# A change to a kernel

A Trainium2 kernel in raw Bass. Each change is traced through the code before it is run; then its result is given, and at the end why.

## The inputs

From the reference program:

~~~python
D_MODEL = 1024
BATCH = 1
SEQ = 256
DEPTH = 2
N_A = DEPTH // 2
N_B = DEPTH - N_A
POOL_WINDOWS = (2, 4, 8, 16)
POOL_GROUP = D_MODEL // len(POOL_WINDOWS)
N_HEADS = 16
HEAD_DIM = 64
N_KV_GROUPS = 4
HEADS_PER_GROUP = N_HEADS // N_KV_GROUPS
CMP_STRIDE = 16
CMP_LEN = 2 * CMP_STRIDE
CMP_HIDDEN = 128
SLC_BLOCK = 64
N_SELECT = 16
WINDOW = 512
Q_BLOCK = 64
N_BRANCH = 3
ROPE_THETA = 500000.0
ROT_DIM = HEAD_DIM // 4
D_FF = 2816
CONV_W = 3
PLE_DIM = 256
EPS = 1e-6
NEG = -1e30
FORCE_SCORE = 1e4
GRID_W = 64
CTX_LEN = 256
N_MOD = 6
SSD_HEADS = 16
SSD_HEAD_DIM = 64
SSD_INNER = SSD_HEADS * SSD_HEAD_DIM
SSD_GROUPS = 4
SSD_STATE = 128
SSD_CONV = 5
SSD_CHUNK = 128
SSD_BC = SSD_GROUPS * SSD_STATE
SSD_CONV_DIM = SSD_INNER + 2 * SSD_BC
SSD_STATE_COLS = SSD_CONV_DIM + 2 * SSD_HEADS
CF_CH = 1024
CF_KERNEL = 31
AB_IN = SSD_INNER + SSD_STATE_COLS + 2 * CF_CH
AB_OUT = SSD_INNER + CF_CH
HG_HEADS = 8
HG_DK = 128
HG_DV = D_MODEL // HG_HEADS
HG_KEY = HG_HEADS * HG_DK
def setup_inputs(seed=0):
    out = dict(first_inputs(seed))
    for name, value in second_inputs(seed + 1).items():
        if name != "x":
            out[name + "_2"] = value
    return out
def setup_inputs(seed=0):
    import zlib
    import numpy as np
    out = dict(_drawn_inputs(seed))
    spreads = {}
    factors = {'cmp_pos_k': 4.206,
     'cf_dw_b_2': 3.074,
     'cf_ln_b_2': 3.688,
     'hg_lb_2': 19.452,
     'norm_kv': 2.987,
     'ssd_conv_b_2': 3.086}
    for name, (base, spread) in spreads.items():
        noise = np.random.default_rng([zlib.crc32(name.encode()), seed]).standard_normal(out[name].shape)
        drawn = base * np.exp(spread * noise) if base else spread * noise
        out[name] = jnp.asarray(drawn.astype(out[name].dtype))
    for name, factor in factors.items():
        out[name] = (out[name] * factor).astype(out[name].dtype)
    return out
~~~

## The kernel

This version passes the check below. Parts that the changes do not touch are left out, as marked.

~~~python
from contextlib import ExitStack, contextmanager
import numpy as np
import concourse.bass as bass
from concourse import mybir
F32 = mybir.dt.float32
F32R = mybir.dt.float32r
BF16 = mybir.dt.bfloat16
I32 = mybir.dt.int32
U32 = mybir.dt.uint32
ALU = mybir.AluOpType
ACT = mybir.ActivationFunctionType
AX = mybir.AxisListType
P = 128
D = 1024
KD = D // P
T = 256
T2 = 2 * T
# ... lines 18 to 34 left out
def stage_semaphores(nc, stage, *names):
    sems = [nc.alloc_semaphore(f"{stage}_{n}") for n in names]
    yield sems
    nc.clear_and_free_semaphores(sems)
    nc.all_engine_barrier(sem_only=True)
class Kit:
# ... lines 41 to 45 left out
        self.ps = ctx.enter_context(nc.psum_tensor("ps", [P, 8, 512], F32))
        self.landed = [ctx.enter_context(nc.semaphore(f"slot_landed{i}")) for i in range(RING)]
    def sb(self, name, shape, dtype=F32):
        return self.ctx.enter_context(self.nc.sbuf_tensor(name, shape, dtype))
    def take(self, n):
        first = self.next_slot
        self.next_slot += n
        return first
# ... lines 54 to 56 left out
    def refill(self, sp, first, count, used, per=1, mult=1, base=0):
# ... lines 58 to 72 left out
    def slot(self, pe, n, i=0):
        at = n % RING
        pe.wait_ge(self.landed[at], 16 * (n // RING + 1) + i * 16)
        return self.ring[:, at]
# ... lines 77 to 89 left out
    squared, summed, rooted, _ = sems
# ... lines 91 to 95 left out
    squared, summed, _, _ = sems
    for t in range(KD):
        pe.wait_ge(squared, t + 1)
        mm = pe.matmul(k.ps[:, NORM_BANK, 0:n], k.ones[:, :], k.sq[:, t, 0:n], start=(t == 0), stop=(t == KD - 1))
    mm.then_inc(summed, 1)
def norm_vector(k, dve, sems, x, h, gain, n):
    _, _, rooted, normed = sems
# ... lines 103 to 110 left out
    k.ones = k.sb("ones", [P, P])
    k.ident = k.sb("ident", [P, P])
    k.eps = k.sb("eps", [P, 1])
    k.sq = k.sb("sq", [P, KD, T2])
    k.root = k.sb("root", [P, T2])
# ... lines 116 to 119 left out
        def _(sp):
            for to, of in loads:
                sp.dma_start(to, of).then_inc(loaded, 16)
            k.prefill(sp)
            sp.wait_ge(loaded, 16 * len(loads))
        @block.gpsimd
        def _(pool):
            pool.memset(k.ones[:, :], 1.0)
            pool.memset(k.eps[:, :], EPS)
            pool.memset(k.ident[:, :], 0.0).then_inc(cleared, 1)
            pool.wait_ge(cleared, 1)
            pool.affine_select(out=k.ident[:, :], in_=k.ident[:, :], compare_op=ALU.not_equal, fill=1.0,
                               base=0, pattern=[[-1, P]], channel_multiplier=1)
def pool_mixer(k, x, gain, scale, rcount_in):
    nc = k.nc
    first = k.take(2)
# ... lines 136 to 145 left out
            def _(sp):
                sp.dma_start(rcount[:, :, :], rcount_in).then_inc(loaded, 16)
                k.refill(sp, first, 2, mixed, mult=4)
            @block.scalar
            def _(act):
                norm_scalar(k, act, norm, x, T)
# ... lines 152 to 187 left out
def product_of_parts(pe, out, w, x, start, stop):
    (w_hi, w_lo), (x_hi, x_lo) = w, x
    pe.matmul(out, w_hi, x_hi, start=start, stop=False)
    pe.matmul(out, w_hi, x_lo, start=False, stop=False)
    return pe.matmul(out, w_lo, x_hi, start=False, stop=stop)
# ... lines 193 to 195 left out
    first = k.take(2 * (KF + DOWN_PAIRS))
    YB = 2
    WB = 2
    with ExitStack() as local:
        def sb(nm, shape, dtype=F32):
            return local.enter_context(nc.sbuf_tensor(f"{name}_{nm}", shape, dtype))
        h_hi = sb("h_hi", [P, KD, T], F32R)
        h_lo = sb("h_lo", [P, KD, T], F32R)
        hid = sb("hid", [P, 2, KF, T], F32R)
        y = k.h[:, 0:2 * YB, T:T2].rearrange("p (b h) t -> p b h t", h=2)
        w_hi = sb("w_hi", [P, WB, 2, TILES, P], F32R)
        w_lo = sb("w_lo", [P, WB, 2, TILES, P], F32R)
# ... lines 208 to 213 left out
            def _(sp):
                k.refill(sp, first, 2 * (KF + DOWN_PAIRS), w_split, per=2)
            def matmul(pe, out, q, half, t, xt, start, stop):
                w = (w_hi[:, q % WB, half, t, :], w_lo[:, q % WB, half, t, :])
                return product_of_parts(pe, out, w, xt, start, stop)
# ... lines 219 to 247 left out
                def split(q, j, i, ring_rounds):
                    act.wait_ge(used, q + 1)
                    for half in range(2):
                        w = k.slot(act, first + 2 * j + half, ring_rounds)
                        act.copy(w_hi[:, j % WB, half], w).then_inc(w_rounded, 1)
# ... lines 253 to 275 left out
                def split(q, j, i, ring_rounds):
                    for half in range(2):
                        dve.wait_ge(w_rounded, 2 * q + half + 1)
                        tt = dve.tensor_tensor(w_lo[:, j % WB, half], k.ring[:, (first + 2 * j + half) % RING], w_hi[:, j % WB, half],
                                               ALU.subtract)
                    tt.then_inc(w_split, 1)
# ... lines 282 to 317 left out
        gate = local.enter_context(nc.sbuf_tensor(f"{name}_gate", [P, 2, T], F32))
# ... lines 319 to 322 left out
            def _(sp):
                sp.dma_start(pt[:, :, :], p_in).then_inc(loaded, 16)
                k.refill(sp, proj_slots, 2, projected, mult=4)
                k.refill(sp, gate_slots, KD, product)
# ... lines 327 to 364 left out
def nsa(k, x, gain_kv, gain_q, pos, rope, gate_w_in, cmp_w1_in, cmp_small_in, masks_in, modulated):
    nc = k.nc
    first, o_slots = k.take(20), k.take(KD * (1 + MOD_PER))
# ... lines 368 to 371 left out
    local = ExitStack()
    with local:
        def sb(name, shape, dtype=F32):
            return local.enter_context(nc.sbuf_tensor(name, shape, dtype))
        qn = sb("qn", [P, PAIRS, T])
        attn = qn
        with ExitStack() as tmp:
            def tb(name, shape, dtype=F32):
                return tmp.enter_context(nc.sbuf_tensor(name, shape, dtype))
# ... lines 381 to 441 left out
                def _(sp):
                    for to, of in ((posf[:, :], pos), (small[:, :], cmp_small_in), (masks[:, :], masks_in),
                                   (gate_w[:, :, :], gate_w_in)):
                        sp.dma_start(to, of).then_inc(loaded, 16)
                    sp.wait_ge(norm[1], 1)
                    sp.dma_start(w1[:, :, :, :], cmp_w1_in).then_inc(w1_loaded, 16)
                    k.refill(sp, first, NK + NV + PAIRS, used)
# ... lines 449 to 815 left out
def linear_residual(k, name, first, inp, n, x, x_cols, modulated):
    nc = k.nc
    cond, bias, mods, weights, gains = modulated
    BANKS, MOD_BANK, TURN_BANK = 6, 6, 7
    with nc.sbuf_tensor(f"{name}_cond", [P, KD, MOD_CG], F32) as padded, nc.sbuf_tensor(f"{name}_rows", [P, MOD_RUN], F32) as rows, \
            stage_semaphores(nc, name, "product", "added", "mod_ready", "mod_used", "mod_taken", "mod_turned") as sems, \
            nc.Block(name=name, no_gpsimd_drain=True) as block:
        product, added, mod_ready, mod_used, mod_taken, mod_turned = sems
        PER = 1 + MOD_PER
        @block.sync
        def _(sp):
            for m in range(KD):
                for i in range(PER):
                    at = first + m * PER + i
                    if i < 2:
                        sp.wait_ge(mod_used if i else product, m + 1)
                    sp.dma_start(k.ring[:, at % RING], k.weights[at + RING]).then_inc(k.landed[at % RING], 16)
        @block.scalar
        def _(act):
            act.activation(padded[:, :, 0:2], cond, ACT.Silu).then_inc(mod_ready, 1)
            act.wait_ge(mod_used, KD)
            act.copy(rows[:, :], k.ps[:, MOD_BANK, :]).then_inc(mod_taken, 1)
# ... lines 838 to 854 left out
        def _(dve):
            dve.memset(padded[:, :, 2:], 0.0).then_inc(mod_ready, 1)
            for m in range(KD):
                dve.wait_ge(product, m + 1)
                dve.tensor_tensor(x[:, m, x_cols], k.ps[:, m % BANKS, 0:n], x[:, m, x_cols], ALU.add).then_inc(added, 1)
            dve.wait_ge(mod_turned, 1)
            mod_keep(k, dve, 0, TURN_BANK, bias, mods, weights, gains)
# ... lines 862 to 896 left out
    at = {}
    def put(name, arr):
        at[name] = (sum(c.shape[1] for c in cl), arr.shape[1])
# ... lines 900 to 946 left out
TT = T2 // P
SH, SP_, SG, SN = 16, 64, 4, 128
SREP = SH // SG
XBC = (SH * SP_ + 2 * SG * SN) // P
XS_TILES = SH * SP_ // P
SCONV, CFK = 5, 31
GRID = 64
ROWS = T // GRID
GH, GC = 8, 64
# ... lines 956 to 966 left out
        def _(act):
            norm_scalar(k, act, norm, x, T)
        @block.tensor
        def _(pe):
            norm_tensor(k, pe, norm, T)
        @block.vector
        def _(dve):
            norm_vector(k, dve, norm, x, x, gain, T)
MOD_CG, MOD_RUN = 32, 512
MOD_PER = P // MOD_CG * MOD_RUN // D
# ... lines 977 to 982 left out
        at = j * MOD_RUN
        if at % D == 0:
            of = w(at // D)
        mm = pe.matmul(k.ps[j * MOD_CG:(j + 1) * MOD_CG, bank, :], padded[:, t, :], of[:, at % D:at % D + MOD_RUN],
                       start=(t == 0), stop=(t == KD - 1))
# ... lines 988 to 990 left out
        mm = pe.transpose(k.ps[:, bank, q * P:(q + 1) * P], rows[:, q * P:(q + 1) * P], k.ident[:, :])
# ... lines 992 to 998 left out
        last = dve.tensor_tensor(mods[:, layer, tiles, :], of, b, ALU.add)
    for which, scale in ((0, 1), (1, 4)):
# ... lines 1001 to 1040 left out
def mod_norm_high(k, act, shift, made, h_hi, rounded, by_column=False):
# ... lines 1042 to 1046 left out
def mod_norm_split(k, dve, norm, x, gain, shift, made, rounded, h_hi, h_lo, h_split, by_column=False):
# ... lines 1048 to 1062 left out
def even_in(k, x, col, gain, shift, zs, xbc, dt, cond, padded, mod_bias, mods, weights, gains):
# ... lines 1064 to 1072 left out
    HALF = TILES // 2
# ... lines 1074 to 1078 left out
    with ExitStack() as local:
        def sb(name, shape, dtype=F32):
            return local.enter_context(nc.sbuf_tensor(f"even_{name}", shape, dtype))
        WB = 3
        h_hi = sb("h_hi", [P, KD, T2], F32R)
        h_lo = sb("h_lo", [P, KD, T2], F32R)
        w_hi = sb("w_hi", [P, WB, HALF, P], F32R)
        w_lo = sb("w_lo", [P, WB, HALF, P], F32R)
        raw = sb("dt_raw", [P, 2, TT * 32])
        scaled = (k.root, k.rstd)
        with stage_semaphores(nc, "even_in", *NORM_SEMS, "made", "rounded", "h_split", "used", "w_rounded", "w_split",
# ... lines 1090 to 1094 left out
            BANKS = 4
# ... lines 1096 to 1254 left out
                def split(g):
                    if g < 2 * NM:
                        n, half = divmod(g, 2)
                        dve.wait_ge(w_rounded, g + 1)
                        dve.tensor_tensor(w_lo[:, g % WB], k.ring[:, at_slot[n] % RING, half * HALF:(half + 1) * HALF, :],
                                          w_hi[:, g % WB], ALU.subtract).then_inc(w_split, 1)
# ... lines 1261 to 1340 left out
def ssd(k, col, tri, dt, zs, xbc):
# ... lines 1342 to 1344 left out
    states = spare[:, TT * SG * SN:].rearrange("p (d f) -> p d f", d=2)
# ... lines 1346 to 1348 left out
    with ExitStack() as local:
        def sb(name, shape, dtype=F32):
            return local.enter_context(nc.sbuf_tensor(name, shape, dtype))
# ... lines 1352 to 1393 left out
            def _(pool):
                pool.memset(ac_t[:, :, :].bitcast(F32), 0.0)
                pool.tensor_copy(ident_b[:, :], k.ident[:, :])
                pool.drain()
                pool.sem_inc(cleared, 1)
# ... lines 1399 to 1450 left out
        with stage_semaphores(nc, "ssd", "rows", "expd", "mixed", "summed", "added", "xdt_made", "xw_made", "faded") as sems, \
# ... lines 1452 to 1535 left out
            def _(dve):
                def spread(i):
                    s, d, c, _ = units[i * SG]
                    if i >= 2:
                        dve.wait_ge(summed, (i - 1) * SG)
                    dve.tensor_tensor(heads(xdt[:, i % 2, :]), heads(xs_tok[:, c, :]),
                                      dt4[:, c, d, :].unsqueeze(2).broadcast_to([P, SH, SP_]), ALU.mult).then_inc(xdt_made, 1)
# ... lines 1543 to 1562 left out
                def gate(u):
# ... lines 1564 to 1579 left out
def even_out(k, x, col, zs, cf, gate):
    nc = k.nc
    first = k.take(2 * KD)
    gain, ln_g, ln_b = col("ssd_norm_g"), col("ln_g"), col("ln_b")
    part, c_root = zs[:, 0:2, :], zs[:, 2, :]
    HALF, WB, BANKS, NS = TILES // 2, 3, 4, 2 * KD
    Z_BANK, MEAN_BANK, C_BANK = 7, 6, 5
    with ExitStack() as local:
        def sb(name, shape, dtype=F32):
            return local.enter_context(nc.sbuf_tensor(f"even_out_{name}", shape, dtype))
        zs_hi, zs_lo = sb("zs_hi", [P, KD, T2], F32R), sb("zs_lo", [P, KD, T2], F32R)
        cf_hi, cf_lo = sb("cf_hi", [P, KD, T2], F32R), sb("cf_lo", [P, KD, T2], F32R)
        w_hi = sb("w_hi", [P, WB, HALF, P], F32R)
        w_lo = sb("w_lo", [P, WB, HALF, P], F32R)
        with stage_semaphores(nc, "even_out", "w_rounded", "w_split", "used", "z_squared", "z_rounded", "z_split", "z_summed",
# ... lines 1595 to 1599 left out
            def _(sp):
                k.refill(sp, first, NS, w_split, mult=2)
# ... lines 1602 to 1677 left out
            def _(dve):
                def split(g):
                    if g < 2 * NS:
                        n, half = divmod(g, 2)
                        dve.wait_ge(w_rounded, g + 1)
                        dve.tensor_tensor(w_lo[:, g % WB], k.ring[:, (first + n) % RING, half * HALF:(half + 1) * HALF, :],
                                          w_hi[:, g % WB], ALU.subtract).then_inc(w_split, 1)
# ... lines 1685 to 1687 left out
                def take_product(n):
# ... lines 1689 to 1695 left out
                    for s in range(SEGS):
                        xs = x[:, m, s * T:(s + 1) * T]
                        last = dve.scalar_tensor_tensor(xs, of[:, s * T:(s + 1) * T], gate[:, m, s:s + 1], xs, ALU.mult, ALU.add)
# ... lines 1699 to 1735 left out
def moe(k, x, segs, gain, shift, gate, router_w, router_b, slot_number, tok_number, hbm, name):
# ... lines 1737 to 1739 left out
    first = k.take(EXPERTS * RING)
    rows_hbm, y_hbm = hbm
    with ExitStack() as local:
        def sb(nm, shape, dtype=F32):
            return local.enter_context(nc.sbuf_tensor(f"{name}_{nm}", shape, dtype))
# ... lines 1745 to 1751 left out
        with nc.sbuf_tensor(f"{name}_token_rows", [P, tt_n, D], F32) as rows:
# ... lines 1753 to 1758 left out
def moe_route(k, x, segs, gain, shift, router_w, router_b, name, n, tt_n, comb, place, chosen, late, most, rows, rows_hbm):
# ... lines 1760 to 1762 left out
    with ExitStack() as local:
        def sb(nm, shape, dtype=F32):
            return local.enter_context(nc.sbuf_tensor(f"{name}_{nm}", shape, dtype))
# ... lines 1766 to 1770 left out
        with stage_semaphores(nc, f"{name}_route", *NORM_SEMS, "made", "ready", "routed", "scored", "picked", "placed",
                              "turned", "kept", "rows_stored") as sems, nc.Block(name=f"{name}_route", no_gpsimd_drain=True) as block:
            norm, (made, ready, routed, scored, picked, placed, turned, kept, rows_stored) = sems[:4], sems[4:]
            UNITS, BANKS = 2 * tt_n, 4
            @block.sync
            def _(sp):
                for tt in range(tt_n):
                    sp.wait_ge(kept, 2 * tt + 2)
                    sp.dma_start(rows_hbm[tt * P:(tt + 1) * P, :], rows[:, tt, :]).then_inc(rows_stored, 16)
                sp.wait_ge(rows_stored, 16 * tt_n)
# ... lines 1781 to 1879 left out
def moe_experts(k, name, tt_n, first, comb, place, chosen, pick, share, slot_number, tok_number, rows_hbm, y_hbm):
    nc = k.nc
    GU = KD
    with ExitStack() as local:
        def sb(nm, shape, dtype=F32):
            return local.enter_context(nc.sbuf_tensor(f"{name}_{nm}", shape, dtype))
        WB = 4
        w_hi = sb("w_hi", [P, WB, 2, 512], F32R)
        w_lo = sb("w_lo", [P, WB, 2, 512], F32R)
# ... lines 1889 to 1900 left out
        with stage_semaphores(nc, f"{name}_experts", "tok_made", "selected", "idx_summed", "idx_made", "got_even", "got_odd",
# ... lines 1902 to 1951 left out
            def _(pe):
# ... lines 1953 to 1964 left out
                def slot(e, j, own_parts, bank, is_first, is_last):
# ... lines 1966 to 2012 left out
            def _(act):
                def split(e, *steps):
                    for j in steps:
                        act.wait_ge(used, step(e, j) + 1)
                        act.copy(w_hi[:, j % WB].rearrange("p h f -> p (h f)"),
                                 k.slot(act, first + GU + j, e).rearrange("p a f -> p (a f)")).then_inc(w_rounded, 1)
# ... lines 2019 to 2022 left out
                def gate(e, upto):
# ... lines 2024 to 2060 left out
            def _(dve):
# ... lines 2062 to 2068 left out
                def split(e, *steps):
                    for j in steps:
                        dve.wait_ge(w_rounded, step(e, j) + 1)
                        dve.tensor_tensor(w_lo[:, j % WB].rearrange("p h f -> p (h f)"),
                                          k.ring[:, (first + GU + j) % RING].rearrange("p a f -> p (a f)"),
                                          w_hi[:, j % WB].rearrange("p h f -> p (h f)"), ALU.subtract).then_inc(w_split, 1)
                def split_own(e, half):
                    dve.wait_ge(own_rounded, e * 2 + half + 1)
                    part = slice(half * 4, (half + 1) * 4)
# ... lines 2078 to 2154 left out
def moe_combine(k, x, segs, gate, name, tt_n, pick, share, rows, y_hbm):
# ... lines 2156 to 2158 left out
    with stage_semaphores(nc, f"{name}_combine", "scaled", "mixed", "turned", *[f"got{t}" for t in range(tt_n)]) as sems, \
            nc.Block(name=f"{name}_combine", no_gpsimd_drain=True) as block:
        (scaled, mixed, turned), got = sems[:3], sems[3:]
        @block.gpsimd
        def _(pool):
            for tt in range(tt_n):
                for c, to in enumerate((rows, other)):
                    pool.indirect_dma_start(out=to[:, tt, :], out_offset=None, in_=y_hbm,
                                            in_offset=bass.IndirectOffsetOnAxis(ap=pick[:, c, tt:tt + 1], axis=0)
                                            ).then_inc(got[tt], 16)
        @block.scalar
        def _(act):
            for tt in range(tt_n):
                act.wait_ge(got[tt], 32)
                act.mul(rows[:, tt, :], rows[:, tt, :], share[:, 0, tt:tt + 1]).then_inc(scaled, 1)
# ... lines 2174 to 2183 left out
        def _(dve):
            for j, s in enumerate(segs):
# ... lines 2186 to 2190 left out
                for m in range(KD):
                    xs = x[:, m, s * T:(s + 1) * T]
                    dve.scalar_tensor_tensor(xs, k.ps[:, j * 4 + m // 2, m % 2 * T:(m % 2 + 1) * T], gate[:, m, s:s + 1], xs,
                                             ALU.mult, ALU.add)
def moe_late(k, x, segs, gate, name, n, tt_n, first, late, fullest):
    nc = k.nc
    with ExitStack() as local:
        def sb(nm, shape):
            return local.enter_context(nc.sbuf_tensor(f"{name}_{nm}", shape, F32))
# ... lines 2200 to 2203 left out
        with stage_semaphores(nc, name, "read", "spread", "diag_made", "product", "gated", "hidden", "down", "added"
                              ) as sems, nc.Block(name=name, no_gpsimd_drain=True) as block:
            read, spread, diag_made, product, gated, hidden, down, added = sems
# ... lines 2207 to 2246 left out
            def _(act):
                with act.If(fullest > P):
                    with act.Fori(0, EXPERTS) as e:
                        for m in range(KE):
                            act.wait_ge(product, e * KE + m + 1)
                            act.wait_ge(hidden, e * KE + m + 1)
                            act.activation(act_g[:, m % 2, :], k.ps[:, m % 2, 0:n], ACT.Silu).then_inc(gated, 1)
            @block.vector
            def _(dve):
                with dve.If(fullest > P):
                    dve.sem_inc(hidden, PRE)
                    dve.sem_inc(added, PRE)
                    with dve.Fori(0, EXPERTS) as ex:
# ... lines 2260 to 2262 left out
                        for m in range(KE):
# ... lines 2264 to 2266 left out
                            if m == 0:
                                dve.wait_ge(spread, ex + 1)
                            dve.tensor_tensor(hid[:, m, :], act_g[:, m % 2, :], k.ps[:, 6, 0:n], ALU.mult).then_inc(hidden, 1)
                        for m in range(KD):
                            dve.wait_ge(down, ex * KD + m + 1 + KD)
                            for j, s in enumerate(segs):
                                xs = x[:, m, s * T:(s + 1) * T]
                                ad = dve.scalar_tensor_tensor(xs, k.ps[:, 4 + m % 2, j * T:(j + 1) * T], gate[:, m, s:s + 1], xs,
                                                              ALU.mult, ALU.add)
# ... lines 2276 to 2282 stand in the diff
            return outer.enter_context(nc.sbuf_tensor(name, shape, dtype))
        q = sb("hg_q", [P, GH, T])
        sg = x[:, :, 0:T]
        o = q
        lb_in = col("hg_lb")
        with ExitStack() as local:
# ... lines 2289 to 2295 stand in the diff
            kx = spare[:, 2:6, :].rearrange("p (s d) t -> p s d t", s=2)
            ket = spare[:, 6:8, :].rearrange("p d (a k) -> p d a k", a=TT)
            gs = (k.root, k.rstd)
            h_hi = tb("hg_h_hi", [P, KD, T2], F32R)
            h_lo = tb("hg_h_lo", [P, KD, T2], F32R)
            w_hi = tb("hg_w_hi", [P, WB, TILES, P], F32R)
            w_lo = tb("hg_w_lo", [P, WB, TILES, P], F32R)
            lb = tb("hg_lbs", [P, 3, GH])
            logs = tb("hg_logs", [P, 2, T2])
            qs = tb("hg_qs", [P, 2, 2, T])
            rin = tb("hg_rin", [P, 2, 3, T])
            rel = tb("hg_rel", [P, 2, 4, T])
# ... lines 2308 to 2327 stand in the diff
                def order(d):
                    ctx_ch = list(range(NCH))
                    lat_ch = list(range(NCH, 2 * NCH))
                    return (ctx_ch + lat_ch) if d == 0 else (ctx_ch[::-1] + lat_ch[::-1])
# ... lines 2332 to 2337 stand in the diff
                    norm_tensor(k, pe, norm, T2)
                    for t in range(KD):
                        pe.wait_ge(h_split, t + 1)
                        pe.wait_ge(w_split, t + 1)
                        wh, wl = [w[:, t % WB].rearrange("p (a b) c -> p a (b c)", a=2) for w in (w_hi, w_lo)]
                        for tt in range(TT):
                            tok = slice(tt * P, (tt + 1) * P)
                            for half in range(2):
                                mm = product_of_parts(pe, k.ps[:, tt * 2 + half, :], (h_hi[:, t, tok], h_lo[:, t, tok]),
# ... lines 2347 to 2350 left out
                    def project(n):
                        pe.wait_ge(w_split, n + 1)
                        if n - F0 < len(PR):
                            pe.wait_ge(v_kept, n - F0 + 1)
                        else:
                            pe.wait_ge(taken, n - F0 - len(PR) + 1)
# ... lines 2357 to 2362 left out
                    def turn_ends(h, d):
                        u = 2 * h + d
                        pe.wait_ge(rels, u + 1)
                        if u:
                            pe.wait_ge(turn_kept, u)
# ... lines 2368 to 2372 left out
                    def attend(h, d):
                        u = 2 * h + d
                        if u:
                            pe.wait_ge(att_kept, u)
# ... lines 2377 to 2381 left out
                        mm.then_inc(atts, 1)
                    def carry(h, d):
                        u = 2 * h + d
                        pe.wait_ge(turn_kept, u + 1)
                        if u:
                            pe.wait_ge(chained, u)
# ... lines 2388 to 2391 left out
                        mm.then_inc(states, 1)
                    def mix(h):
                        pe.wait_ge(att_kept, 2 * h + 2)
                        pe.wait_ge(chained, 2 * h + 2)
                        if h:
                            pe.wait_ge(kept, h)
                        for d in range(2):
                            for a in range(2):
                                pe.matmul(k.ps[:, OUT, a * P:(a + 1) * P], v[:, 2 + a, h * P:(h + 1) * P], att[:, d, a, :],
                                          start=(d == 0 and a == 0), stop=False, skip_group_check=True)
                            for i, c in enumerate(order(d)[NCH:]):
                                cc = c - NCH
                                mm = pe.matmul(k.ps[:, OUT, cc * GC:(cc + 1) * GC], sin[:, d, 1 + i, :],
# ... lines 2405 to 2410 stand in the diff
                            mix(h - 3)
                        if live(h - 2):
                            turn_ends(h - 2, 0)
# ... lines 2414 to 2419 stand in the diff
                        for n in places[1]:
                            project(n)
# ... lines 2422 to 2429 stand in the diff
                        if n < NS:
                            act.wait_ge(used, n + 1)
                            act.copy(w_hi[:, n % WB], k.slot(act, in_slots + n)).then_inc(w_rounded, 1)
# ... lines 2433 to 2436 left out
                    mod_norm_high(k, act, shift, made, h_hi, rounded, by_column=True)
# ... lines 2438 to 2442 left out
                    for i in range(8):
                        if i < 7:
                            act.wait_ge(v_made, i + 1)
                        else:
                            act.wait_ge(used, F0 + WB)
                        act.copy(v[:, i // 2, i % 2 * 512:(i % 2 + 1) * 512], k.ps[:, i, :]).then_inc(v_kept, 1)
                    act.wait_ge(lb3, 1)
                    def keep_turned(h, d):
                        act.wait_ge(turned, 2 * h + d + 1)
                        act.activation(ket[:, d].rearrange("p a k -> p (a k)"), k.ps[:, TURN, :], ACT.Copy).then_inc(turn_kept, 1)
                    def exps(h, d):
                        u = 2 * h + d
                        act.wait_ge(cum, u + 1)
                        if h:
                            act.wait_ge(atts, u - 1)
                        act.activation(ke[:, d, :], logs[:, d, :], ACT.Exp)
                        act.activation(dec[:, h % 2, d, :], dec[:, h % 2, d, :], ACT.Exp)
# ... lines 2460 to 2465 stand in the diff
                        if n >= G0:
                            act.activation(sg[:, n - G0, :], of[:, 0:T], ACT.Silu).then_inc(taken, 1)
                            return
                        h, d = (n - F0) // 3, (n - F0) % 3 - 1
                        if d < 0:
                            act.activation(q[:, h, :], of[:, 0:T], ACT.Silu).then_inc(taken, 1)
                            return
                        if h >= 2:
                            act.wait_ge(rels, 2 * h + d - 3)
                        act.activation(kx[:, h % 2, d, :], of, ACT.Sigmoid).then_inc(taken, 1)
                    def logs_of(h):
                        act.drain()
                        for d in range(2):
                            if h:
                                act.wait_ge(cum, 2 * h + d - 1)
                            act.activation(logs[:, d, :], kx[:, h % 2, d, :], ACT.Ln, scale=lb[:, 1, h:h + 1], bias=lb[:, 0, h:h + 1]
                                           ).then_inc(logged, 1)
                        act.drain()
                        for d in range(2):
                            act.activation(kx[:, h % 2, d, :], kx[:, h % 2, d, :], ACT.Identity, scale=lb[:, 2, h:h + 1],
                                           bias=lb[:, 1, h:h + 1]).then_inc(kx_made, 1)
                    for h in range(ROUNDS):
# ... lines 2488 to 2496 stand in the diff
                            split(n + WB)
                        if live(h - 2):
# ... lines 2499 to 2504 stand in the diff
                            split(n + WB)
                            take(n)
                        for n in places[2]:
                            take(n)
# ... lines 2509 to 2514 stand in the diff
                        if n < NS:
                            dve.wait_ge(w_rounded, n + 1)
                            dve.tensor_tensor(w_lo[:, n % WB], k.ring[:, (in_slots + n) % RING], w_hi[:, n % WB], ALU.subtract
                                              ).then_inc(w_split, 1)
                    dve.tensor_tensor(lb[:, 2, :], lb_in[:, 0:GH], lb_in[:, GH:], ALU.max)
                    dve.drain()
                    for i in range(2):
                        lw = dve.tensor_tensor(lb[:, i, :], lb_in[:, i * GH:(i + 1) * GH], lb[:, 2, :], ALU.subtract)
# ... lines 2523 to 2540 left out
                    def decays(h, d):
# ... lines 2542 to 2567 left out
                        dve.tensor_scalar(rin[:, d, 0, :], rin[:, d, 0, :], 0.0, None, ALU.min).then_inc(cum, 1)
                    def weigh(h, d):
                        u = 2 * h + d
                        dve.wait_ge(expd, u + 1)
# ... lines 2572 to 2578 left out
                        dve.tensor_tensor(qs[:, h % 2, d, :], qs[:, h % 2, d, :], qh, ALU.mult).then_inc(rels, 1)
                    def mask(h, d):
                        dve.wait_ge(atts, 2 * h + d + 1)
# ... lines 2582 to 2587 left out
                        cp.then_inc(att_kept, 1)
                    def chain(h, d):
                        dve.wait_ge(states, 2 * h + d + 1)
                        for i, c in enumerate(order(d)[:-1]):
# ... lines 2592 to 2594 left out
                            dst = sin[:, d, 0, :] if i < NCH - 1 else sin[:, d, 1 + i + 1 - NCH, :]
                            own = k.ps[:, STATE[c % 2], c // 2 * P:(c // 2 + 1) * P]
                            if i == 0:
                                ch = dve.tensor_copy(dst, own)
# ... lines 2599 to 2604 stand in the diff
                            decays(h - 1, 0)
                            decays(h - 1, 1)
                        if live(h - 2):
# ... lines 2608 to 2614 left out
                            split(n + WB)
                        if live(h - 2):
                            mask(h - 2, 1)
# ... lines 2618 to 2665 stand in the diff
    w = a["ab_w_in_2"][0]
    xbc0, dt0 = SH * SP_, SH * SP_ + XBC * P
    cf0 = dt0 + 2 * SH
    tiles = out_tiles(np.concatenate([w[:, :dt0], w[:, cf0:]], axis=1))
    v0, g0 = 8 + XBC, 8 + XBC + 8
    order = [i for m in range(8) for i in (v0 + m, g0 + m)] + list(range(8 + XBC))
# ... lines 2672 to 2695 left out
def second_block_cols(a, cl, at):
    def put(name, arr):
        at[name] = (sum(c.shape[1] for c in cl), arr.shape[1])
        cl.append(arr)
    def spread(row):
        return np.broadcast_to(np.asarray(row).reshape(1, -1), (P, np.asarray(row).size))
# ... lines 2702 to 2722 left out
def second_block_shape_constants():
# ... lines 2724 to 2728 left out
    reset = (np.arange(T2) % GC != 0).astype(np.float32)
    number = (i[:, None, None] + P * np.arange(TT)[None, :, None] + np.zeros((1, 1, 2))).astype(np.float32).reshape(P, 2 * TT)
    return np.concatenate([tri0, tri0.T, tri0 * near, tri0.T * near, tri0 * same, tri0.T * same, np.broadcast_to(reset, (P, T2)),
                           np.broadcast_to(i.astype(np.float32), (P, P)), number], 1)
def second_block(k, x, col, tri, hmask, reset, slot_number, tok_number, modulated, stop=None):
    hbm = (k.nc.dram_tensor("token_rows", [T2, D], F32).ap(), k.nc.dram_tensor("expert_rows", [EXPERTS * P, D], F32).ap())
    k.upto = tri[:, 0, :]
    cond, bias, mods, weights, gains = modulated
# ... lines 2737 to 2749 stand in the diff
        even_out(k, x, col, zs, cf, part(0, 2))
    if stop == "mix0":
        return
    moe(k, x, (0, 1), gains[:, 0, 1], part(0, 3), part(0, 5), router_w, col("router_b"), slot_number, tok_number, hbm, "moe0")
    if stop == "moe0":
        return
    odd_mixer(k, x, col, gains[:, 1, 0], part(1, 0), part(1, 2), hmask, reset)
# ... lines 2757 to 2759 left out
def build_program(nc, ins, out, n_slots, col_at):
    with ExitStack() as ctx:
        k = Kit(nc, ctx, ins["weights"], n_slots)
        stored = ctx.enter_context(nc.semaphore("stored"))
        both = k.sb("both", [P, KD, T2])
# ... lines 2765 to 2773 left out
        def col(name):
            at, n = col_at[name]
            return small[:, at:at + n]
# ... lines 2777 to 2793 left out
        with nc.Block(name="store") as block:
            @block.sync
            def _(sp):
                sp.dma_start(out, x).then_inc(stored, 16)
                sp.wait_ge(stored, 16)
def lay_out(a):
    first, parts, at = first_block_arrays(a)
# ... lines 2801 to 2815 left out
    arrays, at = lay_out({n: np.asarray(v) for n, v in inputs.items()})
# ... lines 2817 to 2824 left out
~~~

## The check

Each version is built for the chip and then run in the instruction-level simulator with its race detector on. The run must end, and the outputs must be finite and agree with the reference within bounds. A version can fail by a data race, a semaphore race, a deadlock, NaN or inf, wrong values, a read of memory that it has not written, or a refusal by the build. The simulator fills memory that was never written with NaN and refuses most reads of bytes that still belong to an earlier tile.

## Change 1, to the kernel above

~~~diff
--- before.py
+++ after.py
@@ -2276,7 +2276,7 @@
                             ad.then_inc(added, 1)
 def odd_mixer(k, x, col, gain, shift, gate, hmask, reset):
     nc = k.nc
-    in_slots, o_slots = k.take(40), k.take(8)
+    in_slots = k.take(48)
     outer = ExitStack()
     with outer:
         def sb(name, shape, dtype=F32):
@@ -2289,7 +2289,7 @@
             def tb(name, shape, dtype=F32):
                 return local.enter_context(nc.sbuf_tensor(name, shape, dtype))
             WB = 3
-            NS, F0, G0 = 40, 8, 32
+            NS, F0, G0, O0 = 48, 8, 32, 40
             v = k.sq[:, :, :].rearrange("p a b -> p (a b)").rearrange("p (a v) -> p a v", a=TT)
             spare = k.h[:, :, :].rearrange("p a b -> p (a b)").rearrange("p (a t) -> p a t", t=T2)
             ke = spare[:, 0:2, :]
@@ -2308,20 +2308,27 @@
             dec = tb("hg_dec", [P, 2, 2, 2 * NCH])
             att = tb("hg_att", [P, 2, 2, P])
             sin = tb("hg_s_in", [P, 2, NCH + 1, P])
+            unit = tb("hg_unit", [P, 2 * GH - 1])
+            osq = kx.rearrange("p s d t -> p (s d t)").rearrange("p (h t) -> p h t", h=GH)
+            LATE = GH - 2
+            FACTOR = (2, 2, 3, 3, 4, 4, 5, 5)
+            o_hi, o_lo = h_hi[:, :, 0:T], h_lo[:, :, 0:T]
             QB, QM, KM, KB = range(4)
             HC = GC // 2
             PR, TURN, ATT, STATE, OUT = (0, 1, 2), 3, 4, (5, 6), 7
             with stage_semaphores(nc, "odd", *NORM_SEMS, "made", "rounded", "h_split", "used", "w_rounded", "w_split",
                                   "lb1", "lb2", "lb3", "v_made", "v_kept", "taken", "logged", "kx_made", "cum", "expd", "rels",
-                                  "turned", "turn_kept", "atts", "att_kept", "states", "chained", "mixed", "kept") as sems, \
+                                  "turned", "turn_kept", "atts", "att_kept", "states", "chained", "mixed", "kept",
+                                  "unit_made", "o_squared", "o_summed", "o_rooted", "o_inverted", "o_spread", "o_normed", "o_rounded", "o_split") as sems, \
                     nc.Block(name="odd", no_gpsimd_drain=True) as block:
                 norm, (made, rounded, h_split, used, w_rounded, w_split, lb1, lb2, lb3, v_made, v_kept, taken, logged, kx_made,
-                       cum, expd, rels, turned, turn_kept, atts, att_kept, states, chained, mixed, kept) = sems[:4], sems[4:]
+                       cum, expd, rels, turned, turn_kept, atts, att_kept, states, chained, mixed, kept,
+                       unit_made, o_squared, o_summed, o_rooted, o_inverted, o_spread, o_normed, o_rounded, o_split) = sems[:4], sems[4:]
                 def tiles(h):
                     if h < GH:
                         return [[F0 + 3 * h + i] for i in range(3)]
                     at = G0 + 4 * (h - GH)
-                    return [[at, at + 1], [at + 2], [at + 3]] if at < NS else [[], [], []]
+                    return [[at, at + 1], [at + 2], [at + 3]] if at < O0 else [[], [], []]
                 ROUNDS = GH + 3
                 def live(h):
                     return 0 <= h < GH
@@ -2332,6 +2339,11 @@
                 @block.sync
                 def _(sp):
                     k.refill(sp, in_slots, NS, w_split)
+                @block.gpsimd
+                def _(pool):
+                    pool.memset(unit[:, :], 0.0)
+                    pool.drain()
+                    pool.memset(unit[:, GH - 1:GH], 1.0).then_inc(unit_made, 1)
                 @block.tensor
                 def _(pe):
                     pe.sem_inc(used, WB)
@@ -2405,6 +2417,28 @@
                                                qs[:, h % 2, d, cc * GC:(cc + 1) * GC], start=False, stop=(d == 1 and i == NCH - 1),
                                                skip_group_check=True)
                         mm.then_inc(mixed, 1)
+                    def sum_squares(part, first, last):
+                        pe.wait_ge(o_squared, part + 1)
+                        n = last - first
+                        for h in range(first, last):
+                            r = h - first
+                            mm = pe.matmul(k.ps[0:n, OUT, T:T2], unit[:, GH - 1 - r:GH - 1 - r + n], osq[:, h, :],
+                                           start=(r == 0), stop=(r == n - 1))
+                        mm.then_inc(o_summed, 1)
+                    def spread(h, first, last, part):
+                        n = last - first
+                        pe.wait_ge(o_inverted, part + 1)
+                        at = h % 2 * T
+                        pe.matmul(k.ps[:, FACTOR[h], at:at + T], k.ident[0:n, h - first:h - first + 1].broadcast_to([n, P]),
+                                  logs[0:n, part, 0:T], start=True, stop=True).then_inc(o_spread, 1)
+                    def out_part(m, heads):
+                        n = O0 + m
+                        pe.wait_ge(w_split, n + 1)
+                        for t in heads:
+                            pe.wait_ge(o_split, t + 1)
+                            mm = product_of_parts(pe, k.ps[:, m, 0:T], (w_hi[:, n % WB, t, :], w_lo[:, n % WB, t, :]),
+                                                  (o_hi[:, t, :], o_lo[:, t, :]), t == 0, t == GH - 1)
+                        return mm
                     for h in range(ROUNDS):
                         places = tiles(h)
                         if live(h - 3):
@@ -2414,6 +2448,10 @@
                             attend(h - 2, 0)
                         for n in places[0]:
                             project(n)
+                        if h == GH + 1:
+                            pe.wait_ge(unit_made, 1)
+                            pe.wait_ge(kept, LATE + 1)
+                            sum_squares(0, 0, LATE)
                         if live(h - 2):
                             carry(h - 2, 0)
                             turn_ends(h - 2, 1)
@@ -2422,8 +2460,25 @@
                         if live(h - 2):
                             attend(h - 2, 1)
                             carry(h - 2, 1)
+                        if h == GH + 1:
+                            pe.wait_ge(taken, G0 - F0 + GH - 2)
+                            for t in range(4):
+                                spread(t, 0, LATE, 0)
                         for n in places[2]:
                             project(n)
+                    for t in range(4, LATE):
+                        spread(t, 0, LATE, 0)
+                    pe.wait_ge(kept, GH)
+                    sum_squares(1, LATE, GH)
+                    pe.wait_ge(taken, G0 - F0 + GH)
+                    for m in range(WB):
+                        out_part(m, range(LATE))
+                    for t in range(LATE, GH):
+                        spread(t, LATE, GH, 1)
+                    for m in range(WB):
+                        out_part(m, range(LATE, GH)).then_inc(used, 1)
+                    for m in range(WB, KD):
+                        out_part(m, range(GH)).then_inc(used, 1)
                 @block.scalar
                 def _(act):
                     def split(n):
@@ -2460,6 +2515,10 @@
                         act.activation(qs[:, h % 2, d, :], gs[d][:, T:], ACT.Exp)
                         act.activation(rel[:, d, QB:QM + 1, :], rin[:, d, 0:2, :], ACT.Exp)
                         act.activation(rel[:, d, KM:KB + 1, :], rin[:, d, 1:3, :], ACT.Exp, scale=-1.0).then_inc(expd, 1)
+                    def root(part, n):
+                        act.wait_ge(o_summed, part + 1)
+                        act.activation(logs[0:n, part, 0:T], k.ps[0:n, OUT, T:T2], ACT.Sqrt, scale=1.0 / P, bias=k.eps[0:n, 0:1]
+                                       ).then_inc(o_rooted, 1)
                     def take(n):
                         act.wait_ge(used, n + 1 + WB)
                         of = k.ps[:, PR[(n - F0) % 3], :]
@@ -2488,9 +2547,14 @@
                         places = tiles(h)
                         if live(h - 3):
                             act.wait_ge(mixed, h - 2)
+                            if h - 3 == GH - 1:
+                                act.activation(osq[:, h - 3, :], k.ps[:, OUT, 0:T], ACT.Square).then_inc(o_squared, 1)
                             act.activation(o[:, h - 3, :], k.ps[:, OUT, 0:T], ACT.Copy).then_inc(kept, 1)
                         if live(h - 2):
                             keep_turned(h - 2, 0)
+                        if h == GH + 1:
+                            act.wait_ge(rels, 2 * GH)
+                            act.activation(osq[:, 0:LATE, :], o[:, 0:LATE, :], ACT.Square).then_inc(o_squared, 1)
                         if live(h - 1):
                             exps(h - 1, 0)
                         for n in places[0]:
@@ -2499,6 +2563,8 @@
                             keep_turned(h - 2, 1)
                         if live(h - 1):
                             exps(h - 1, 1)
+                        if h == GH + 1:
+                            root(0, LATE)
                         for n in places[0]:
                             take(n)
                         for n in places[1]:
@@ -2509,6 +2575,16 @@
                             split(n + WB)
                         if live(h):
                             logs_of(h)
+                        if h == GH + 1:
+                            act.activation(osq[:, LATE, :], o[:, LATE, :], ACT.Square)
+                    def round_out(t):
+                        act.wait_ge(o_normed, t + 1)
+                        act.copy(o_hi[:, t, :], o[:, t, :]).then_inc(o_rounded, 1)
+                    root(1, GH - LATE)
+                    for t in range(GH):
+                        round_out(t)
+                    for n in range(O0 + WB, NS):
+                        split(n)
                 @block.vector
                 def _(dve):
                     def split(n):
@@ -2599,6 +2675,22 @@
                             else:
                                 ch = dve.scalar_tensor_tensor(dst, src, dec[:, h % 2, d, c:c + 1], own, ALU.mult, ALU.add)
                         ch.then_inc(chained, 1)
+                    def invert(part, n):
+                        dve.wait_ge(o_rooted, part + 1)
+                        dve.reciprocal(logs[0:n, part, 0:T], logs[0:n, part, 0:T]).then_inc(o_inverted, 1)
+                    def gate_out(first, last):
+                        dve.wait_ge(taken, G0 - F0 + last)
+                        dve.wait_ge(o_squared, 1 + first // LATE)
+                        dve.wait_ge(kept, last)
+                        dve.tensor_tensor(o[:, first:last, :], o[:, first:last, :], sg[:, first:last, :], ALU.mult)
+                    def norm_out(t):
+                        dve.wait_ge(o_spread, t + 1)
+                        at = t % 2 * T
+                        dve.scalar_tensor_tensor(o[:, t, :], o[:, t, :], col("hg_norm_g"), k.ps[:, FACTOR[t], at:at + T], ALU.mult, ALU.mult
+                                                 ).then_inc(o_normed, 1)
+                    def split_out(t):
+                        dve.wait_ge(o_rounded, t + 1)
+                        dve.tensor_tensor(o_lo[:, t, :], o[:, t, :], o_hi[:, t, :], ALU.subtract).then_inc(o_split, 1)
                     for h in range(ROUNDS):
                         places = tiles(h)
                         if live(h - 1):
@@ -2618,48 +2710,34 @@
                             chain(h - 2, 1)
                         if live(h - 1):
                             weigh(h - 1, 1)
+                        if h == GH + 1:
+                            invert(0, LATE)
+                            gate_out(0, LATE)
+                            dve.drain()
                         for n in places[2]:
                             split(n + WB)
-        with stage_semaphores(nc, "hg_out", "squared", "summed", "rooted", "normed", "product") as sems, \
-                nc.Block(name="hgrn_readout", no_gpsimd_drain=True) as block:
-            squared, summed, rooted, normed, product = sems
-            oo = o[:, :, :].rearrange("p (a b) t -> p a (b t)", b=2)
-            @block.sync
-            def _(sp):
-                k.refill(sp, o_slots, 8, product)
-            @block.scalar
-            def _(act):
-                for a in range(4):
-                    act.activation(k.sq[:, a, :], oo[:, a, :], ACT.Square).then_inc(squared, 1)
-                for a in range(4):
-                    act.wait_ge(summed, a + 1)
-                    act.activation(k.sq[:, 4 + a, :], k.ps[:, a, :], ACT.Sqrt, scale=1.0 / P, bias=k.eps[:, 0:1]).then_inc(rooted, 1)
-            @block.tensor
-            def _(pe):
-                for a in range(4):
-                    pe.wait_ge(squared, a + 1)
-                    pe.matmul(k.ps[:, a, :], k.ones[:, :], k.sq[:, a, :], start=True, stop=True).then_inc(summed, 1)
-                pe.wait_ge(normed, 4)
-                for m in range(KD):
-                    w = k.slot(pe, o_slots + m)
-                    for t in range(KD):
-                        mm = pe.matmul(k.ps[:, m, 0:T], w[:, t, :], o[:, t, :], start=(t == 0), stop=(t == KD - 1))
-                    mm.then_inc(product, 1)
-            @block.vector
-            def _(dve):
-                for a in range(4):
-                    dve.wait_ge(rooted, a + 1)
-                    dve.reciprocal(k.sq[:, 4 + a, :], k.sq[:, 4 + a, :])
+                    for t in range(4):
+                        norm_out(t)
+                        if t:
+                            split_out(t - 1)
+                    gate_out(LATE, GH)
+                    invert(1, GH - LATE)
                     dve.drain()
-                    dve.scalar_tensor_tensor(oo[:, a, :], oo[:, a, :], col("hg_norm_g"), k.sq[:, 4 + a, :], ALU.mult, ALU.mult)
-                    dve.drain()
-                    dve.tensor_tensor(o[:, 2 * a:2 * a + 2, :], o[:, 2 * a:2 * a + 2, :], sg[:, 2 * a:2 * a + 2, :], ALU.mult
-                                      ).then_inc(normed, 1)
-                for m in range(KD):
-                    dve.wait_ge(product, m + 1)
-                    xs = x[:, m, T:T2].rearrange("p (r w) -> p r w", r=ROWS)
-                    dve.scalar_tensor_tensor(xs, k.ps[:, m, 0:T].rearrange("p (w r) -> p r w", r=ROWS), gate[:, m, 1:2], xs,
-                                             ALU.mult, ALU.add)
+                    for t in range(4, LATE):
+                        norm_out(t)
+                        split_out(t - 1)
+                    split_out(LATE - 1)
+                    for t in range(LATE, GH):
+                        norm_out(t)
+                    for t in range(LATE, GH):
+                        split_out(t)
+                    for m in range(KD):
+                        if O0 + m + WB < NS:
+                            split(O0 + m + WB)
+                        dve.wait_ge(used, O0 + m + 1 + WB)
+                        xs = x[:, m, T:T2].rearrange("p (r w) -> p r w", r=ROWS)
+                        dve.scalar_tensor_tensor(xs, k.ps[:, m, 0:T].rearrange("p (w r) -> p r w", r=ROWS), gate[:, m, 1:2], xs,
+                                                 ALU.mult, ALU.add)
 def second_block_stream(a):
     mod = modulation_stream(a)
     out = []
@@ -2737,13 +2815,9 @@
     def part(layer, i):
         return mods[:, layer, i * KD:(i + 1) * KD, :]
     router_w = col("router_w").rearrange("p (t e) -> p t e", t=KD)
-    with ExitStack() as local:
-        def sb(name, shape):
-            return local.enter_context(k.nc.sbuf_tensor(name, shape, F32))
-        zs = sb("zs", [P, KD, T2])
+    with k.nc.sbuf_tensor("zs", [P, KD, T2], F32) as zs:
         cf = k.h
-        dt = sb("dt", [P, TT, 2 * SH])
-        with k.nc.sbuf_tensor("xbc", [P, XBC, T2], F32) as xbc:
+        with k.nc.sbuf_tensor("dt", [P, TT, 2 * SH], F32) as dt, k.nc.sbuf_tensor("xbc", [P, XBC, T2], F32) as xbc:
             padded = xbc[:, XBC - 2, 0:KD * MOD_CG].rearrange("p (t r) -> p t r", t=KD)
             even_in(k, x, col, gains[:, 0, 0], part(0, 0), zs, xbc, dt, cond, padded, bias, mods, weights, gains)
             ssd(k, col, tri, dt, zs, xbc)
~~~

### Trace

1. The hunks in order.
 - `take(48)` replaces 40 + 8 slots; `NS` becomes 48 and `O0 = 40`.
 - New tile `unit`; view `osq` over `kx`; `o_hi`/`o_lo` over `h_hi`/`h_lo`; `FACTOR` banks 2 to 5; nine new semaphores; `at < O0`.
 - Pool fills `unit`.
 - PE gains `sum_squares` (bank OUT = 7, columns T:T2), `spread` (FACTOR banks), `out_part` (banks 0 to 7), woven into round 9 and the tail.
 - ACT gains squares, `root` into `logs`, `round_out`, and splits 43 to 47.
 - DVE gains `invert`, `gate_out`, `norm_out`, `split_out`, and the final add. The `hgrn_readout` block goes.
 - `dt` now closes with `xbc`, before `even_out`.

2. Weight counts. `pe.sem_inc(used, WB)` gives 3, and `split(n)` waits `used >= n+1`. Round 9 has tiles 36 to 39, so its splits reach 42; round 10 has at = 40, empty. The DVE final loop splits 43 + m for m = 0..4, and ACT splits the same 43..47. `split(43)` needs used 44, which is `out_part(0, late)`: 3 + 41 = 44. The final add waits `O0 + m + 1 + WB` = 44 + m, the same count. At m = 3 PE needs w_split 44, which DVE gives at m = 0 before its add. No cycle there.

3. Are `kx` bytes free for `osq`? ACT waits `rels, 2 * GH` = 16, given by `weigh(7,1)`. `take` itself overwrites `kx` on the `rels` count of the head two before, and takes in rounds 8 and 9 write only `sg`. The square reads `o[:, 0:6]`; `o[:,5]` was an ACT write in round 8. `mix(6)` waits `kept` 6 and ACT waits `mixed` 7, so that write has completed. Closed by `pe.wait_ge(kept, h)`.

4. `osq[:, 6]` reads `o[:, 6]`, copied by ACT earlier in round 9. `root(0)` lies between: it waits `o_summed` 1, and PE waited `kept, LATE + 1` = 7 before that sum. `o_squared` 2 is on the later head-7 square, after `osq[:,6]` on the same strict FIFO, so the second sum finds both heads.

5. `unit` has 15 columns with the one at index 7. For n = 6, r = 0 takes 7:13 and r = 5 takes 2:8; the one lands in column r. For n = 2, 7:9 and 6:8. Pool drains between its memsets, and PE waits `unit_made`. `spread` uses an ident column broadcast, K = 6 or 2, so every output row is the reciprocal row of that head. Operands are F32 in SBUF, outputs PSUM: legal for PE.

6. Bank 7. The first sum follows `kept` 7, so ACT has left the bank. Can `mix(7)` in round 10 start while `root(0)` reads? PE issues `spread(0)` first, which waits `o_inverted` 1, after `o_rooted` 1. The second sum waits `kept` 8, after both ACT reads. Closed.

7. `logs` reuse: `root(0)` writes part 0 in round 9; `rels` 16 came after the cumulative work and `exps(7, ...)` on the same ACT queue. `invert` waits `o_rooted`, `spread` waits `o_inverted`. Ordered.

8. Banks for the early spreads. PE waits taken 30, so tile 37 is out; 29 % 3 = 2, so bank 2 is done with; `carry(7,1)` waited `turn_kept` 16, so bank 3 is free. Heads 0 and 1 share bank 2, halves 0:256 and 256:512. Can `norm_out(0)`, which needs only `o_spread` 1, read bank 2 while `spread(1)` writes it? DVE first runs `split(42)`, which waits w_rounded 43, ACT's `split(42)` waits used 43, and that is `project(39)`, issued after spreads 0 to 3. The Trainium skill on TensorE states that matmuls complete in program order. Closed for heads 0 to 3.

9. Heads 4 and 5 share bank 4. Before `norm_out(4)` DVE passes `invert(1)`, needing `o_rooted` 2, hence `o_summed` 2, from a sum issued after both spreads. Closed as well.

10. Heads 6 and 7 share bank 5 (`FACTOR[6] = FACTOR[7] = 5`). PE runs `for t in range(LATE, GH): spread(t, LATE, GH, 1)` back to back; each waits only `o_inverted` 2, already reached. DVE, after `split_out(5)`, runs `norm_out(6)`, waiting `o_spread` 7. PE waited `o_split` 6 inside the early `out_part`, so DVE is already parked at that wait when `spread(6)` ends. The count 7 releases a DVE read of bank 5 columns 0:256, while `spread(7)` is the next PE instruction, writing bank 5 columns 256:512 on all partitions. Does anything make DVE await `o_spread` 8? That wait stands in `norm_out(7)`, after the read. Does PE await `o_normed`? Only through `o_split` 7, after `spread(7)`. Nothing orders the pair. The Trainium skill on PSUM says a TensorE write and a VectorE read in one bank and quadrant collide even at disjoint columns, and must be guarded by bank.

11. The rest. `out_part` on bank 2 follows `o_split` 6, hence after `norm_out(1)`; banks 0 and 1 follow taken 32; bank 5 in `out_part(5)` follows `o_split` 8. `o_hi` writes follow used 43, so the last reads of `h_hi` are over. `gate_out` waits `o_squared` and is drained before `norm_out`. `dt` is not an argument of `even_out`.

12. Values, counts and liveness agree on the printed lines. The one opening is bank 5: `spread(7)` writing against `norm_out(6)` reading, unordered, and adjacent in time on any ordinary schedule. The bytes are disjoint, so a byte-only detector would let it by; the check counts bank conflicts. The forecast is a data race by PSUM bank.

Verdict before the run: it fails with a data race (chance of passing: 36 in 100).

### Result

The version failed with a data race.

~~~text
PsumBankConflict: PSUM bank conflict (core 0): DVE READ(ps) and the earlier PE WRITE(ps) both use PSUM bank 5, partitions 0-31, and nothing orders them: the earlier instruction is PE instruction #9099 and engine DVE is only synchronized with PE instructions through #9098.
Prior Instruction I-18014 :  PE Matmult wait:S[odd_o_inverted]>=2 out=[dt.float32@ps_set+2816:[[4096, 128], [1, 256]]] in=[dt.float32@hg_logs_set+512:[[1024, 2], [1, 256]], dt.float32@ident_set+1:[[128, 2], [0, 128]]] start_tensor_calc=True stop_tensor_calc=True tile_size=(32, 128) tile_position=(0, 0)  update:S[odd_o_spread]++1
Current Instruction I-19527 : DVE TensorScalarPtr wait:S[odd_o_spread]>=7 out=[dt.float32@hg_q_set+1536:[[2048, 128], [1, 256]]] in=[dt.float32@hg_q_set+1536:[[2048, 128], [1, 256]], dt.float32@cols_set+1432:[[1441, 128], [1, 1]], dt.float32@ps_set+2560:[[4096, 128], [1, 256]]] op0=AluOpType.mult reverse0=False op1=AluOpType.mult reverse1=False apply_transpose=False is_tensor_scalar_addr=False is_scalar_tensor_tensor=True is_tensor_tensor_scan=False negate_second_output=False  update:S[odd_o_normed]++1
~~~

## Trying a fix

Step 10 found it: `o_spread` 7 releases `norm_out(6)` reading bank 5 at `ps_set+2560`, while `spread(7)`, PE #9099, writes `ps_set+2816` there. The wait covers PE only through #9098. Each `norm_out` must await both spreads of its `FACTOR` pair.

~~~diff
--- before.py
+++ after.py
@@ -2685,5 +2685,5 @@
                         dve.tensor_tensor(o[:, first:last, :], o[:, first:last, :], sg[:, first:last, :], ALU.mult)
                     def norm_out(t):
-                        dve.wait_ge(o_spread, t + 1)
+                        dve.wait_ge(o_spread, (t // 2 + 1) * 2)
                         at = t % 2 * T
                         dve.scalar_tensor_tensor(o[:, t, :], o[:, t, :], col("hg_norm_g"), k.ps[:, FACTOR[t], at:at + T], ALU.mult, ALU.mult
~~~

Heads 6 and 7 now both wait for count 8, so both writes of bank 5 precede either read. Pairs 0-1, 2-3 and 4-5 get 2, 4 and 6 directly. PE issues each pair with no wait on DVE between its two spreads, so the larger counts bring no cycle. No value or space changes. The remaining risk is a later conflict that the first failure hid, in the readout tail or beyond it. Chance of passing: 87 in 100.

The patched version passed the check.

The run confirms that the check passes with both spreads of a pair awaited; the patched version was not run on a chip. The patch cures the fault and gives up only the overlap of `norm_out(6)` with `spread(7)`; steps 8 and 9 found the other pairs ordered already. The forecast's "no wait on DVE between its two spreads" is false: each `spread` has `pe.wait_ge(o_inverted, part + 1)`, which DVE raises, but the pair's first spread has already met that count. The printed lines show no other place to mend.

## Why change 1 failed

The rule that decides, in the message and in the Trainium skill on PSUM, is that bank and quadrant are guarded, not bytes. That page measured a collision error for disjoint columns and wrong read data, so a chip would be harmed when the two overlap in time; not run here.

Before the change, one matmul in `hgrn_readout` filled a whole bank, `k.ps[:, a, :]`, for two heads. Its reader waited `summed` for it, and the next matmul wrote another bank.

The trace in hindsight. Step 10 decided it and holds. Steps 2 and 8 lean on the `used` increments of `project`, which stand in left-out lines; steps 3 and 7 lean on left-out readers of `kx` and `logs`. The patched version differs from the failing one only in the `norm_out` wait, and its pass bears out in the simulator what the trace closed about the weight counts, `osq`, bank 7 and `logs`. Steps 8 and 9 found heads 0 to 5 ordered by other waits; the patched wait now orders them directly too, so the passing run does not test those two findings. The trace named no second fault.

To carry over. When two results share a PSUM bank and quadrant in separate column ranges, check that each read is ordered against every write there by another engine, either after the write or before it, and not merely after the write of its own columns.
